# A change to a kernel

A Trainium2 kernel in raw Bass. Each change is traced through the code before it is run; then its result is given, and at the end why.

## The inputs

From the reference program:

~~~python
D_MODEL = 1024
BATCH = 1
SEQ = 256
DEPTH = 2
N_MIXERS = 2
Q_BLOCK = 128
ROPE_THETA = 10000.0
NORM_EPS = 1e-6
DIFF_HEAD_DIM = 64
DIFF_HEADS = D_MODEL // (2 * DIFF_HEAD_DIM)
DIFF_QK_WIDTH = DIFF_HEADS * 2 * DIFF_HEAD_DIM
DIFF_V_DIM = 2 * DIFF_HEAD_DIM
DIFF_V_WIDTH = DIFF_HEADS * DIFF_V_DIM
MLA_NOPE = 128
MLA_ROPE = 64
MLA_QK_DIM = MLA_NOPE + MLA_ROPE
MLA_V = 128
MLA_HEADS = D_MODEL // MLA_V
MLA_Q_LORA = 3 * D_MODEL // 8
MLA_KV_LORA = D_MODEL // 4
MLA_A_WIDTH = MLA_Q_LORA + MLA_KV_LORA + MLA_ROPE
N_GROUPS = 8
EXPERTS_PER_GROUP = 8
N_EXPERTS = N_GROUPS * EXPERTS_PER_GROUP
TOP_K = 2
EXPERT_FF = D_MODEL // 4
DEPTH_2 = 1
HEAD_DIM = 64
N_HEADS_SWA = D_MODEL // (2 * HEAD_DIM)
N_KV_SWA = max(1, N_HEADS_SWA // 4)
N_HEADS_FOX = D_MODEL // (2 * HEAD_DIM)
WINDOW = 128
BLOCK = 128
D_FF = ((8 * D_MODEL // 3 + 127) // 128) * 128
CONV_WIDTH = 3
EPS = 1e-6
NEG = -1e30
Q_A = N_HEADS_SWA * HEAD_DIM
KV_A = N_KV_SWA * HEAD_DIM
F_B = N_HEADS_FOX
def setup_inputs(seed=0):
    out = dict(first_inputs(seed))
    for name, value in second_inputs(seed + 1).items():
        if name != "x":
            out[name + "_2"] = value
    return out
def setup_inputs(seed=0):
    import zlib
    import numpy as np
    out = dict(_drawn_inputs(seed))
    spreads = {}
    factors = {'diff_lambda_k2': 4.106,
     'mla_q_a_norm': 5.603,
     'mla_kv_a_norm': 2.992,
     'mla_q_norm': 7.694,
     'mla_k_norm': 5.313,
     'moe_b_group': 3.882,
     'moe_b_expert': 3.93,
     'b_ada_2': 3.371,
     'g_attn_2': 7.717,
     'b_f_2': 3.42,
     'sinks_2': 170.309,
     'g_mlp_2': 4.803,
     'conv_b_2': 8.0}
    for name, (base, spread) in spreads.items():
        noise = np.random.default_rng([zlib.crc32(name.encode()), seed]).standard_normal(out[name].shape)
        drawn = base * np.exp(spread * noise) if base else spread * noise
        out[name] = __import__('jax').numpy.asarray(drawn.astype(out[name].dtype))
    for name, factor in factors.items():
        out[name] = (out[name] * factor).astype(out[name].dtype)
    return out
~~~

## The kernel

This version passes the check below. Parts that the changes do not touch are left out, as marked.

~~~python
import math
from contextlib import ExitStack
import numpy as np
import concourse.bass as bass
from concourse import mybir
ALU = mybir.AluOpType
ACT = mybir.ActivationFunctionType
F32 = mybir.dt.float32
I32 = mybir.dt.int32
AX = mybir.AxisListType.X
P = 128
S = 256
TT = S // P
D = 1024
DC = D // P
# ... lines 16 to 18 left out
NB = 512
RING = 12
UNIT = 2048
# ... lines 22 to 36 left out
HEADS = 8
ROT = 64
MLA_Q, MLA_KV, MLA_QK, NOPE = 384, 256, 192, 128
# ... lines 40 to 44 left out
class Kind:
    def __init__(self, experts, cap):
        self.experts, self.cap, self.step = experts, cap, experts * (cap + 1)
# ... lines 48 to 73 left out
    diagonal, earlier = np.where(k <= q, q - k, FAR), np.where(q + P - k < WINDOW, q + P - k, FAR)
    dist = np.concatenate([diagonal, earlier, diagonal], 1)
    before = (np.arange(P)[:, None] < np.arange(P)[None, :]).astype(np.float32)
# ... lines 77 to 81 left out
def build(nc, t, out):
    with ExitStack() as ctx:
        def sb(name, shape, dt=F32):
            return ctx.enter_context(nc.sbuf_tensor(name, shape, dt))
        class Signal:
            def __init__(self, handle, base=0):
                self.sem, self.base = handle, base
# ... lines 89 to 93 left out
        def shared(kind, total):
            if kind not in counted_up:
                counted_up[kind] = [ctx.enter_context(nc.semaphore(kind)), 0]
            signal = Signal(*counted_up[kind])
            counted_up[kind][1] += total
            return signal
# ... lines 100 to 103 left out
        A = sb("A", [P, 8192])
# ... lines 105 to 113 left out
        ident, ones, before = at["ident"], at["ones"], at["before"]
# ... lines 115 to 139 left out
        modrow = sb("modrow", [P, NB])
# ... lines 141 to 143 left out
        bank = [ctx.enter_context(nc.psum_tensor(f"bank{i}", [P, NB], F32)) for i in range(8)]
# ... lines 145 to 147 left out
        unit_done = sem("unit_done")
        dve_step, pool_step = sem("dve_step"), sem("pool_step")
        class Steps:
            def __init__(self, signal):
                self.count_sem, self.n, self.eng = signal, 0, None
# ... lines 153 to 164 left out
        def plan(view, src):
            cursor[0] += 1
            return take((cursor[0] - 1) % RING, view, src)
        def plan_experts():
            base = len(units)
            from_ring = [(cursor[0] + k) % RING for k in range(RING)]
            first = [RING + 2, RING + 3, RING, RING + 1] + from_ring[0:11] + [RING + 4, RING + 5, RING + 6, from_ring[11]]
# ... lines 172 to 176 left out
        def slot(u):
            s = units[u][2]
            if s < RING:
                return ring[:, s, :]
            s -= RING
            return BC[:, s * UNIT:(s + 1) * UNIT] if s < IN_BC else A[:, (s - IN_BC) * UNIT:(s - IN_BC + 1) * UNIT]
        def load_unit(sp, u):
            view, src, s, nth, earlier = units[u]
            if earlier is not None:
                sp.wait_ge(*unit_done(earlier + 1))
            sp.dma_start(view(slot(u)), src).then_inc(unit_full[s].sem, 16)
# ... lines 188 to 191 left out
        def norm_stage(tile_ready, gain, shift=None, extra=(), late_root=False):
            st = Stage()
# ... lines 194 to 276 left out
        def keep_warm(pe, b, width, times=1):
            for _ in range(times):
                nc.tensor.matmul(bank[b][:, 0:width], ident, konst[:, P:P + width], start=True, stop=True)
        class OutStage:
            def __init__(self, blocks, add_to, heads_norm=None, gain=None):
                self.blocks, self.add_to, self.heads_norm, self.gain = blocks, add_to, heads_norm, gain
                self.summed, self.added = shared("block_summed", 2), shared("block_added", 2 * TT)
                self.turned = shared("turn_done", 4)
                self.out_v, self.out_a = shared("turn_out_v", TT), shared("turn_out_a", TT)
# ... lines 286 to 320 left out
            def product(self, pe, n):
                for u, view, cn, _ in self.blocks[n][1]:
# ... lines 323 to 328 left out
                    i.then_inc(unit_done.sem, 1)
            def add(self, dve, tt, n):
                if tt == 0:
                    dve.wait_ge(*self.summed(n + 1))
                else:
                    dve.wait_ge(*unit_done(self.blocks[n][1][-1][0] + 1))
                self.add_to(tt, n, bank[2 * (1 - tt) + n][:, :]).then_inc(self.added.sem, 1)
            def ready(self, eng, tt):
                eng.wait_ge(*self.added(2 * (tt + 1)))
            def tensor(self, pe, i, heads_ready):
                if self.heads_norm:
                    if i == HEADS - 1:
                        self.turn_heads(pe, 0, 0, heads_ready)
                    if i == HEADS + 2:
                        self.turn_heads(pe, 0, 1, heads_ready)
                    counts = (2, 2, 0, 2, 2, 2, 1, 1)
                else:
                    if i == HEADS:
                        self.turn_heads(pe, 0, 0, heads_ready)
                        self.turn_heads(pe, 0, 1, heads_ready)
                    counts = (0, 2, 2, 2, 2, 2, 2, 2)
                if i >= HEADS:
                    self.pieces(pe, sum(counts[:i - HEADS]), sum(counts[:i - HEADS + 1]))
                if i == 2 * HEADS - 1:
                    self.turn_heads(pe, 1, 0, heads_ready)
                    self.left = sum(counts)
# ... lines 355 to 357 left out
            def scalar(self, act, i):
                if i == (HEADS - 1 if self.heads_norm else HEADS):
                    self.evac_heads(act, 0, 0)
                if i == 2 * HEADS - 1:
                    self.evac_heads(act, 1, 0)
# ... lines 363 to 376 left out
        def project_stage(name, ready, lhs, blocks, evac, fold=None, sbanks=(0, 1, 2, 3), turn_next=None, parted=None):
            st = Stage()
            copied = shared("product_copied", TT * len(blocks))
# ... lines 380 to 383 left out
            def tensor(pe):
                for n, (w, parts) in enumerate(blocks):
                    if n >= 2:
                        pe.wait_ge(*copied(2 * (n - 1)))
                    total = sum(p[2] for p in parts)
                    for tiles in ([(0,), (1,)] if n == 0 else [(0, 1)]):
                        if n == 0:
                            ready(pe, tiles[0])
                        seen = 0
                        for u, view, cn, keep in parts:
                            split = parted if parted and n == 0 and tiles[0] == 0 and seen == 0 else None
                            if split:
                                pe.wait_ge(*split(16))
                            else:
                                unit_here(pe, u)
                            for tt in tiles:
                                for c in range(cn):
                                    if split and c == cn // 2:
                                        unit_here(pe, u)
                                    if turn_next and n == 0 and tt == 0 and seen + c == total - 2:
                                        turn_next(pe)
                                    i = nc.tensor.matmul(ps(n, tt)[:, 0:w], lhs(seen + c, tt), view(slot(u))[:, c, :],
                                                         start=(seen + c == 0), stop=(seen + c == total - 1))
                            seen += cn
                            if tiles[-1] == 1:
                                i.then_inc((unit_done if not keep else kept[0]).sem, 1)
# ... lines 410 to 416 left out
            def block_ready(eng, n):
                if n in kept_of:
                    eng.wait_ge(*kept[0](kept_of[n]))
                else:
                    eng.wait_ge(*unit_done(last_unit(n) + 1))
            def drain(eng):
                for n, (w, parts) in enumerate(blocks):
                    block_ready(eng, n)
                    for tt in range(TT):
                        evac(eng, n, tt, ps(n, tt)[:, 0:w]).then_inc(copied.sem, 1)
                    if fold:
                        fold(eng, n)
            st.tensor, st.drain, st.copied = tensor, drain, copied
            return st
        def square_units(w, ncols, order="(p c)", kc=DC, per=4, col0=0, nb=NB):
            src = w.rearrange("(p c) n -> p c n", c=kc) if order == "(p c)" else w.rearrange("(c p) n -> p c n", p=P)
            blocks = []
            for n0 in range(0, ncols, nb):
                wd = min(nb, ncols - n0)
                parts = []
                for c0 in range(0, kc, per):
                    cn = min(per, kc - c0)
                    def view(a, wd=wd, cn=cn):
                        return a[:, 0:cn * wd].rearrange("p (c n) -> p c n", c=cn)
                    u = plan(view, src[:, c0:c0 + cn, col0 + n0:col0 + n0 + wd])
                    parts.append((u, view, cn, False))
                blocks.append((wd, parts))
            return blocks
        def turn_stage(name, ready, jobs, scalar_only=False, fill_ready=None, banks=(4, 5),
                       beside=None):
            st = Stage()
            fills = [jobs[i:i + 2] for i in range(0, len(jobs), 2)]
            by_scalar = [scalar_only or f % 2 == 1 for f in range(len(fills))]
            turned, out_v, out_a = (shared("turn_done", len(fills)), shared("turn_out_v", by_scalar.count(False)),
                                    shared("turn_out_a", by_scalar.count(True)))
            def left(eng, f):
                (eng.wait_ge(*(out_a if by_scalar[f] else out_v)(by_scalar[0:f + 1].count(by_scalar[f]))))
            def tensor(pe):
                ready(pe)
                for f, fill in enumerate(fills):
                    if beside:
                        beside(pe, f)
                    if f >= len(banks):
                        left(pe, f - len(banks))
                    if fill_ready:
                        fill_ready(pe, f)
                    for k, (src, w, dst, scale) in enumerate(fill):
                        for tt in range(TT):
                            i = nc.tensor.transpose(bank[banks[f % len(banks)]][0:w, k * S + tt * P:k * S + (tt + 1) * P],
                                                    src(tt), ident)
                    i.then_inc(turned.sem, 1)
            def evac(eng, scalar):
                for f, fill in enumerate(fills):
# ... lines 470 to 472 left out
                    for k, (src, w, dst, scale) in enumerate(fill):
                        ps = bank[banks[f % len(banks)]][0:w, k * S:(k + 1) * S]
                        if scalar and scale is not None:
                            i = nc.scalar.activation(dst, ps, ACT.Identity, scale=scale)
                        elif scalar:
                            i = nc.scalar.activation(dst, ps, ACT.Copy)
                        elif scale is not None:
                            i = nc.vector.tensor_scalar(dst, ps, scale, None, ALU.mult)
                        else:
                            i = nc.vector.tensor_copy(dst, ps)
                    i.then_inc((out_a if scalar else out_v).sem, 1)
            def vector(dve):
                evac(dve, False)
            def scalar(act):
                evac(act, True)
# ... lines 488 to 494 stand in the diff
                            turned_in=pT, heads_ready=None, beside=None):
            st = Stage()
            items = TT * HEADS
            maps = len(heads[0][0])
            outs = 1 if mix else maps
            scored, masked, maxed = (shared("head_scored", maps * items), shared("head_masked", maps * items),
                                     shared("head_maxed", TT * sink))
            exped, mixed, turned = (shared("head_exped", items), shared("head_mixed", items if mix else 0),
                                    shared("head_turned", items))
            copied, summed, stored = (shared("head_copied", items), shared("head_summed", items),
                                      shared("head_stored", items))
# ... lines 506 to 513 left out
            def tensor(pe):
                ready(pe)
                def score(i):
# ... lines 517 to 519 left out
                    if beside:
                        beside.keys_ready(pe, i)
                    for m in range(maps):
                        pairs = heads[h][0][m]
# ... lines 524 to 527 left out
                def turn(i):
                    tt, h, w = place(i)
                    pe.wait_ge(*(mixed if mix else exped)(i + 1))
                    if i >= 1:
                        pe.wait_ge(*copied(i))
                    for m in range(outs):
                        for j in range(tt + 1):
                            x = nc.tensor.transpose(turn_bank[:, m * w + j * P:m * w + (j + 1) * P],
                                                    SC[:, i % 3, m, j * P:(j + 1) * P], ident)
                    x.then_inc(turned.sem, 1)
                def sum_v(i):
                    tt, h, w = place(i)
                    pe.wait_ge(*copied(i + 1))
                    if i >= 1:
                        pe.wait_ge(*stored(i))
                    dv_w = P // outs
                    for m in range(outs):
                        for j in range(tt + 1):
                            x = nc.tensor.matmul(out_bank[:, m * dv_w:(m + 1) * dv_w],
                                                 turned_p[:, i % 3, m * w + j * P:m * w + (j + 1) * P], heads[h][1](j, m),
# ... lines 548 to 550 left out
                    score(i)
                if filler:
                    filler.tensor(pe, 0)
                if beside:
                    beside.tensor(pe, 0)
                for i in range(items):
                    turn(i)
                    if i + ahead < items:
# ... lines 559 to 565 stand in the diff
                    out.tensor(pe, i, heads_out)
                    sum_v(i)
                out.tensor_end(pe, heads_out)
            def heads_out(eng, tt, g):
                if heads_ready:
                    heads_ready(eng, tt, g)
                else:
                    eng.wait_ge(*stored(HEADS * tt + 4 * g + 4))
            def vector(dve):
# ... lines 575 to 590 left out
                def weigh(i):
# ... lines 592 to 595 left out
                    if i >= 3:
                        dve.wait_ge(*stored(i - 2))
                    dv.done(nc.vector.reciprocal(rden[:, i % 3, 0:maps], den[:, i % 3, 0:maps]))
                    if mix:
# ... lines 600 to 605 left out
                def store(i):
# ... lines 607 to 615 left out
                    x.then_inc(stored.sem, 1)
# ... lines 617 to 631 left out
            def scalar(act):
                def exps(i):
                    tt, h, w = place(i)
                    if h < sink:
                        act.wait_ge(*maxed(sink * tt + h + 1))
                    for m in range(maps):
                        if h >= sink:
                            act.wait_ge(*masked(maps * i + m + 1))
                        x = nc.scalar.activation(SC[:, i % 3, m, 0:w], SC[:, i % 3, m, 0:w], ACT.Exp, scale=-1.0,
                                                 bias=nmax[:, i % 3, m:m + 1], accum_out=den[:, i % 3, m:m + 1])
                    if h < sink:
                        x = nc.scalar.activation(dsink[:, i % 3, :], dsink[:, i % 3, :], ACT.Exp)
                    x.then_inc(exped.sem, 1)
                def copy(i):
                    tt, h, w = place(i)
                    act.wait_ge(*turned(i + 1))
                    if i >= 3:
                        act.wait_ge(*summed(i - 2))
                    nc.scalar.activation(turned_p[:, i % 3, 0:outs * w], turn_bank[:, 0:outs * w],
                                         ACT.Copy).then_inc(copied.sem, 1)
                exps(0)
                exps(1)
                for i in range(items):
                    copy(i)
                    if i + 2 < items:
                        exps(i + 2)
                    if filler and i < HEADS:
                        filler.scalar(act, i)
                    if beside:
                        beside.scalar(act, i)
                    if squares and i >= 1:
                        act.wait_ge(*stored(i))
                        squares(act, i - 1)
                    out.scalar(act, i)
                if squares:
                    act.wait_ge(*stored(items))
                    squares(act, items - 1)
            def done(eng):
                eng.wait_ge(*stored(items))
# ... lines 671 to 712 left out
        first = sem("first")
# ... lines 714 to 723 left out
        n1 = norm_stage(lambda eng, tt: eng.wait_ge(*x_in[tt](16 * (2 - tt))), gains[:, 0, 0, :], extra=[(first, N_FIRST)],
# ... lines 725 to 758 left out
        def copy_qkv(eng, n, tt, ps):
            n1.have_root(eng)
            dst = qk_rows[:, tt, n * NB:(n + 1) * NB] if n < 4 else v_rows[:, tt, (n - 4) * NB:(n - 3) * NB]
            return nc.scalar.activation(dst, ps, ACT.Copy, scale=n1.rstd[:, tt:tt + 1])
        p1_sq, p1_ss, p1_rs = shared("head_sq", 8), shared("head_ss", 8), shared("head_rs", 8)
        sq1 = hn[:, 0, :].rearrange("p (b n) -> p b n", b=2)
        rot1 = hn[:, 1, :].rearrange("p (b n) -> p b n", b=2)
        def square_qk(act, n):
            if n >= 4:
                return
            for tt in range(TT):
                j = 2 * n + tt
                act.wait_ge(*p1.copied(j + 1))
                if j >= 2:
                    act.wait_ge(*p1_ss(j - 1))
                nc.scalar.activation(sq1[:, j % 2, :], qk_rows[:, tt, n * NB:(n + 1) * NB], ACT.Square).then_inc(p1_sq.sem, 1)
# ... lines 775 to 785 left out
        def rope_vector(dve):
            for n in range(4):
                for tt in range(TT):
                    j = 2 * n + tt
                    x = qk_rows[:, tt, n * NB:(n + 1) * NB].rearrange("p (g d) -> p g d", d=ROT)
# ... lines 791 to 805 left out
                po.done(nc.gpsimd.tensor_scalar(stat[:, 96:104], stat[:, a:a + 8], 1.0 / ROT, EPS, ALU.mult, ALU.add))
                nc.gpsimd.tensor_tensor(stat[:, b:b + 8], stat[:, 96:104], half[:, 0:8], ALU.pow).then_inc(p1_rs.sem, 1)
        qkT = BC[:, 0:8192].rearrange("p (j s) -> p j s", s=S)
        jobs = []
        for h in range(HEADS):
            for qk in range(2):
                jobs.append((lambda tt, c0=qk * D + h * P: qk_rows[:, tt, c0:c0 + P], P, qkT[:, 2 * h + qk, :], None))
        def t1_ready(pe):
            pe.wait_ge(*p1_qk(1))
        t1 = turn_stage("t1", t1_ready, jobs)
        class Conditioning:
            def __init__(self, g0, g1, heads, at_bank):
                self.bank = bank[at_bank]
                w = t["w_ada_2"].rearrange("(p c) n -> p c n", c=DC)
                total = g1 - g0
                self.jobs = [[] for _ in range(heads)]
                self.copied = shared("mod_copied", total)
                self.stored = shared("mod_stored", 16 * total)
                self.total, self.g0 = total, g0
                for k in range(total * DC):
                    g, c = g0 + k // DC, k % DC
                    u = plan(lambda a: a, w[:, c, g * UNIT:(g + 1) * UNIT])
                    self.jobs[k * heads // (total * DC)].append((g, c, u))
            def tensor(self, pe, h):
                for g, c, u in self.jobs[h]:
                    if c == 0 and g > self.g0:
                        pe.wait_ge(*self.copied(g - self.g0))
                    unit_here(pe, u)
                    for q in range(4):
                        i = nc.tensor.matmul(self.bank[32 * q:32 * q + 32, :], cond_c[:, c:c + 1].broadcast_to([P, 32]),
                                             slot(u)[:, q * NB:(q + 1) * NB], start=(c == 0), stop=(c == DC - 1))
                    i.then_inc(unit_done.sem, 1)
            def scalar(self, act, h):
                for g, c, u in self.jobs[h]:
                    if c < DC - 1:
                        continue
                    j = g - self.g0
                    act.wait_ge(*unit_done(u + 1))
                    if g > 0:
                        act.wait_ge(*self.stored(16 * j))
                    nc.scalar.activation(modrow[:, :], self.bank[:, :], ACT.Copy).then_inc(self.copied.sem, 1)
                    act.wait_ge(*self.copied(j + 1))
                    act.dma_start(mod_dram[g * UNIT:(g + 1) * UNIT].rearrange("(q n) -> q n", q=4),
                                  modrow[0:P:32, :]).then_inc(self.stored.sem, 16)
            def bank_read(self, eng):
                eng.wait_ge(*self.copied(self.total))
            def ready(self, eng):
                eng.wait_ge(*self.stored(16 * self.total))
        class KeepWarm:
            def tensor(self, pe, h):
                keep_warm(pe, 1, NB)
            def bank_read(self, pe):
                pass
            def scalar(self, act, h):
                pass
        cond1 = Conditioning(0, 1, HEADS, 3)
        def diff_head(h):
            def part(m):
                a, b = m * ROT, (m + 1) * ROT
                return [(lambda tt: qkT[a:b, 2 * h, tt * P:(tt + 1) * P], lambda k0, k1: qkT[a:b, 2 * h + 1, k0:k1])]
            return [part(0), part(1)], lambda kt, m: v_rows[:, kt, h * P:(h + 1) * P]
        n_sq, n_rs, n_out = shared("sum_sq", TT * HEADS), shared("sum_rs", TT * HEADS), shared("sum_out", 4)
        sub_sq = BC[:, 9728:9728 + 2 * P].rearrange("p (t d) -> p t d", t=2)
        def a1_ready(pe):
            t1.ready(pe)
            pe.wait_ge(*set_up(1))
            pe.wait_ge(*p1.copied(12))
        def causal_bias(i, m, dve):
# ... lines 874 to 880 left out
        def sub_norm(dve, tt, g):
            first = HEADS * tt + 4 * g
            dve.wait_ge(*n_rs(first + 4))
            o = hn[:, tt, 4 * g * P:(4 * g + 4) * P].rearrange("p (h d) -> p h d", d=P)
            nc.vector.tensor_tensor(o, o, stat[:, 80 + first:84 + first].unsqueeze(2).broadcast_to([P, 4, P]),
# ... lines 886 to 892 left out
        def add_x(tt, n, ps):
            xs = X[:, tt, n * NB:(n + 1) * NB]
# ... lines 895 to 897 left out
        o1 = OutStage(square_units(t["diff_w_out"][0], D, order="(c p)"), add_x, sub_norm, subln)
        a1 = attention_stage("a1", a1_ready, [diff_head(h) for h in range(HEADS)], ROT ** -0.5, causal_bias, o1,
                             filler=cond1, mix=True, squares=sub_squares,
                             heads_ready=lambda eng, tt, g: eng.wait_ge(*n_out(2 * tt + g + 1)))
        def moe(layer, name, x_ready, x_free, rows_free, slots_free, filler, after_norm=None):
            st = Stage()
            nrm = norm_stage(x_ready, gains[:, 1, layer, :], late_root=True)
            st.norm = nrm
            gain = gains[:, 1, layer, :]
            table_in, logits, gexp, gexp_in = (shared("table_in", 48), shared("logits", 1), shared("gexp", 2),
                                               shared("gexp_in", 1))
            picked, counted, ranked = shared("picked", 1), shared("counted", 2), shared("ranked", 1)
            rank_spread, ordered = shared("rank_spread", 1), shared("ordered", 1)
            diagonal, replicated, overflow = shared("diagonal", 1), shared("replicated", 1), shared("overflow", 1)
            one_hot, gathered = shared("one_hot", BLOCKS), shared("gathered", 2 * BLOCKS)
            tokens_v, tokens_a = shared("tokens_v", BLOCKS), shared("tokens_a", BLOCKS)
            exped, hid_ready, h_turned = (shared("gate_exped", BLOCKS), shared("hid_ready", BLOCKS),
# ... lines 915 to 990 left out
            def tensor(pe):
# ... lines 992 to 1060 left out
                def block(b, m, kind, following, i=None):
                    n, u0 = kind.experts, base + m
                    def here(u):
                        s, nth = units[u][2:4]
                        pe.wait_ge(*unit_full[s](16 * nth if i is None else i * (16 * LOOPED) + 16 * nth))
# ... lines 1066 to 1068 left out
                    for part in range(2):
                        for q in range(n):
                            here(u0 + part * n + q)
                        next(g).then_inc(unit_done.sem, n)
# ... lines 1073 to 1094 left out
                    next(g).then_inc(unit_done.sem, n)
# ... lines 1096 to 1151 left out
            def vector(dve):
# ... lines 1153 to 1266 left out
                def block(b, m, kind, following, i=None):
# ... lines 1268 to 1272 left out
                    if following is not None:
# ... lines 1274 to 1277 left out
                        make_hot(pair_iota if following is PAIR else quad_iota, col_now, P, wait).then_inc(one_hot.sem, 1)
# ... lines 1279 to 1290 left out
                    else:
                        wait(nc.vector.tensor_scalar(row_now, pair_row if kind is PAIR else quad_row, float(first_col(b)),
# ... lines 1293 to 1297 left out
                    nc.vector.tensor_copy(yrow[:, 0:NB], SIDE[0][:, :]).then_inc(rows_v.sem, 1)
# ... lines 1299 to 1303 left out
                with dve.If(over > 0):
# ... lines 1305 to 1324 left out
                    with dve.Fori(0, E) as e:
                        with dve.Fori(0, WINDOWS) as k:
# ... lines 1327 to 1343 left out
                            nc.vector.tensor_copy(f_rows_at[:, NB:D], SIDE[1][0:CAP, :]).then_inc(f_rows.sem, 1)
            def scalar(act):
                for tt in range(TT):
                    act.wait_ge(*nrm.rooted(tt + 1))
                    nc.scalar.activation(tokens_by_channel[:, tt, :, :], X[:, tt, :].rearrange("p (j c) -> p c j", c=DC),
                                         ACT.Copy, scale=nrm.rstd[:, tt:tt + 1]).then_inc(hn_ready.sem, 1)
# ... lines 1350 to 1352 left out
                nc.scalar.activation(stat[:, 9:10], half[:, 0:1], ACT.Copy).then_inc(f_down.sem, 1)
# ... lines 1354 to 1362 left out
                def block(b, m, kind, following, i=None):
# ... lines 1364 to 1372 left out
                    nc.scalar.activation(yrow[:, NB:D], SIDE[1][:, :], ACT.Copy).then_inc(rows_a.sem, 1)
# ... lines 1374 to 1386 left out
            def sync(sp):
                def load(m, w, expert, i=None):
                    u = base + m
                    s, earlier = units[u][2], units[u][4]
                    if earlier is not None:
                        sp.wait_ge(*unit_done(earlier + 1 if i is None else i * (12 * PER) + (earlier + 1)))
                    expert_src = w[bass.ds(expert, 1), :, :].rearrange("e (p c) n -> p (e c n)", p=P)
                    sp.dma_start(slot(u), expert_src).then_inc(unit_full[s].sem, 16)
# ... lines 1395 to 1460 left out
        n2 = norm_stage(m1.ready, gains[:, 0, 1, :], late_root=True)
        A_WIDTH = MLA_Q + MLA_KV + ROT
        def copy_a(eng, n, tt, ps):
            n2.have_root(eng)
            return nc.scalar.activation(hn[:, tt, n * NB:n * NB + ps.shape[1]], ps, ACT.Copy, scale=n2.rstd[:, tt:tt + 1])
        pe_zeroed = sem("pe_zeroed")
        a_sq, a_rs = shared("sum_sq", 4), shared("sum_rs", 2)
        a_parts = [(0, MLA_Q), (MLA_Q, MLA_Q + MLA_KV)]
        def latent_scalar(act, k):
            a, b = a_parts[k]
            act.wait_ge(*pa.copied(2 * k + 2))
# ... lines 1472 to 1474 left out
        pa = project_stage("pa", n2.tile, hT_lhs, square_units(t["mla_w_a"][0], A_WIDTH), copy_a, latent_scalar,
# ... lines 1476 to 1484 left out
        t3 = turn_stage("t3", lambda pe: pe.wait_ge(*pa.copied(2)),
# ... lines 1486 to 1488 left out
                        fill_ready=lambda pe, f: pe.wait_ge(*pa.copied(2 if f == 0 else 4)))
        q_l = A[:, 0:3072].rearrange("p (t h d) -> p t h d", t=TT, h=HEADS)
        k_l = A[:, 3072:6144].rearrange("p (t h d) -> p t h d", t=TT, h=HEADS)
        v_l = A[:, 6144:8192].rearrange("p (t h d) -> p t h d", t=TT, h=HEADS)
        def copy_q(eng, n, tt, ps):
            eng.wait_ge(*a_rs(1))
            return nc.scalar.activation(q_l[:, tt, 2 * n:2 * n + 2, :], ps.rearrange("p (h d) -> p h d", h=2), ACT.Copy,
                                        scale=stat[:, 448 + tt:449 + tt])
        def copy_kv(eng, n, tt, ps):
# ... lines 1498 to 1500 left out
            nc.scalar.activation(k_l[:, tt, 2 * n:2 * n + 2, 0:NOPE], kv[:, :, 0:NOPE], ACT.Copy, scale=r)
            return nc.scalar.activation(v_l[:, tt, 2 * n:2 * n + 2, :], kv[:, :, NOPE:], ACT.Copy, scale=r)
        pq = project_stage("pq", lambda pe, tt: t3.ready(pe), lambda c, tt: cT[:, c, tt * P:(tt + 1) * P],
                           square_units(t["mla_w_qb"][0], 1536, kc=3, per=3, nb=2 * MLA_QK), copy_q,
                           lambda act, n: heads_scalar(act, (2 * n, 2 * n + 1)))
        kv_src = t["mla_w_kvb"][0].rearrange("(p c) n -> p c n", c=2)
        kv_blocks = []
        for n in range(2):
            u = plan(lambda a: a.rearrange("p (c n) -> p c n", c=2), kv_src[:, :, n * 1024:(n + 1) * 1024])
            for hf in range(2):
                kv_blocks.append((NB, [(u, lambda a, hf=hf: a.rearrange("p (c n) -> p c n", c=2)[:, :, hf * NB:(hf + 1) * NB],
# ... lines 1512 to 1517 stand in the diff
                   for n in range(4) for tt in range(TT)]
        L_HEADS = 2
        l_spare = (hn[:, :, :].rearrange("p t d -> p (t d)"), hT[:, :, :].rearrange("p c s -> p (c s)"))
        def l_squares(j):
            return l_spare[j % 2][:, 0:L_HEADS * MLA_QK].rearrange("p (h d) -> p h d", h=L_HEADS)
        def heads_scalar(act, items):
            for j in items:
                x, qk, tt = l_items[j]
                act.wait_ge(*l_pe(2))
                act.wait_ge(*(pkv if qk else pq).copied(j % 8 // 2 * 2 + 2))
# ... lines 1528 to 1530 left out
        pkv = project_stage("pkv", q_left, lambda c, tt: cT[:, 3 + c, tt * P:(tt + 1) * P], kv_blocks, copy_kv,
                            lambda act, n: heads_scalar(act, (8 + 2 * n, 9 + 2 * n)))
        def heads_gpsimd(pool):
            for j in range(len(l_items)):
# ... lines 1535 to 1537 left out
                po.done(nc.gpsimd.tensor_scalar(mean, stat[:, a:a + n], 1.0 / MLA_QK, EPS, ALU.mult, ALU.add))
                nc.gpsimd.tensor_tensor(stat[:, b:b + n], mean, half[:, 0:n], ALU.pow).then_inc(l_rs.sem, 1)
        def heads_vector(dve):
            for tt in range(TT):
                nc.vector.tensor_copy(k_l[:, tt, :, NOPE:], hn[:, tt, MLA_Q + MLA_KV:A_WIDTH].unsqueeze(1)
# ... lines 1543 to 1564 left out
        peT = BC[:, 16 * S:32 * S].rearrange("p (h k s) -> p h k s", h=HEADS, k=2)
        def l_turn(name, x, k, **how):
            jobs = []
            for h in range(HEADS):
                jobs.append((lambda tt, h=h: x[:, tt, h, 0:NOPE], P, nopeT[:, h, k, :], mla_gain[:, 5 + k:6 + k]))
                jobs.append((lambda tt, h=h: x[:, tt, h, NOPE:], ROT, peT[0:ROT, h, k, :], None))
            return turn_stage(name, lambda pe: pe.wait_ge(*l_qk(8 * k + 8)), jobs, **how)
        def condition(pe, first, last):
# ... lines 1573 to 1588 stand in the diff
            nc.gpsimd.memset(BC[ROT:P, 16 * S:32 * S], 0.0).then_inc(pe_zeroed.sem, 1)
        def l_turned(pe):
            pe.wait_ge(*pe_zeroed(1))
            t4q.ready(pe)
            t4k.ready(pe)
        def latent_head(h):
# ... lines 1595 to 1612 stand in the diff
            t4k.ready(eng)
        first_half_2, second_half_2 = scored_by(a2, 1, HEADS + 3), scored_by(a2, 1, 2 * HEADS - 1)
        m2 = moe(1, "m2", o2.ready, a2.ready, rows_turned,
                 [(m, rows_turned) for m in range(4, 12)] +
                 [(0, first_half_2), (2, first_half_2), (1, second_half_2), (3, second_half_2)], KeepWarm(), lambda pool: conditioning_gpsimd(pool))
        m2_units = (m2_base, m2_base + 3 * E)
        mod_in, mod_ready = sem("mod_in"), sem("mod_ready")
        b_cols = stat[:, 256:288].rearrange("p (k c) -> p k c", k=4)
        MOD = (0, 1, 3, 4)
        def conditioning_gpsimd(pool):
            cond3.ready(pool)
            for k, m in enumerate(MOD):
                pool.dma_start(modc[:, k, :], mod_dram[m * D:(m + 1) * D].rearrange("(p c) -> p c", c=DC)
                               ).then_inc(mod_in.sem, 16)
                pool.dma_start(b_cols[:, k, :], t["b_ada_2"][m * D:(m + 1) * D].rearrange("(p c) -> p c", c=DC)
                               ).then_inc(mod_in.sem, 16)
# ... lines 1629 to 1636 left out
        n3 = norm_stage(m2.ready, modc[:, 1, :], shift=modc[:, 0, :], extra=[(mod_ready, 1)])
# ... lines 1638 to 1642 left out
        def z_unit(col):
            return plan(wide_unit, in_src[:, :, col:col + 2 * P])
        z_blocks = square_units(t["w_in_2"], 264, col0=VB + 2 * P)
        z_blocks.append((2 * P, [(z_unit(VB), wide_unit, DC, False)]))
        kv_unit = z_unit(KA)
        z_blocks.append((P, [(kv_unit, lambda a: wide_unit(a)[:, :, P:], DC, True)]))
        z_at = (VB + 2 * P, VB, VA)
        def copy_z(eng, n, tt, ps):
            return nc.scalar.activation(z[:, tt, z_at[n]:z_at[n] + ps.shape[1]], ps, ACT.Copy)
# ... lines 1652 to 1660 left out
        def channel_block(pe, f, b):
            u = turned_units[f]
            unit_here(pe, u)
            w = wide_unit(slot(u))
# ... lines 1665 to 1667 left out
            if f == 0 or b == 1:
                i.then_inc(unit_done.sem, 1)
        def channels_tensor(pe):
            for f in range(5):
                if f < 4:
                    pe.wait_ge(*pz.copied(4 if f < 2 else 6))
# ... lines 1674 to 1680 left out
            def tensor(self, pe, i):
                if i < 4:
                    f = 5 + i // 2
                    if i % 2 == 0:
                        z_left(pe, f - 4 if f == 5 else 4)
                    channel_block(pe, f, i % 2)
                elif i < HEADS:
                    keep_warm(pe, 3, 2 * P)
            def scalar(self, act, i):
                if i == 0:
                    channels_evac(act, 5)
# ... lines 1692 to 1700 left out
        def channels_evac(eng, f):
            eng.wait_ge(*unit_done(turned_units[f] + 1))
# ... lines 1703 to 1729 left out
        def forget_vector(dve):
            dve.wait_ge(*pz.copied(2))
# ... lines 1732 to 1776 left out
        def z_ready(pe):
            pe.wait_ge(*pz.copied(6))
# ... lines 1779 to 1781 left out
        SWA_PAIRS = HEADS // 2
        def head_pair(h):
            k0 = h // 2 if h < SWA_PAIRS else 2 + h - SWA_PAIRS
# ... lines 1785 to 1822 left out
        def gate_gpsimd(pool, k):
            m = (2, 5)[k]
            pool.dma_start(gate_rows[k], mod_dram[m * D:(m + 1) * D].partition_broadcast(P)).then_inc(gate_in[k].sem, 16)
            pool.dma_start(gate_bias[k], t["b_ada_2"][m * D:(m + 1) * D].partition_broadcast(P)).then_inc(gate_in[k].sem, 16)
# ... lines 1827 to 1868 left out
        def mlp_tensor(pe):
# ... lines 1870 to 1889 left out
            for n in range(2 * PAIRS):
# ... lines 1891 to 1896 left out
                i.then_inc(unit_done.sem, 1)
# ... lines 1898 to 1912 left out
        def mlp_scalar(act):
            for j in range(PAIRS):
                for h in range(2):
                    n = 2 * j + h
                    act.wait_ge(*unit_done(up_units[j][h] + 1))
                    if j >= 2:
                        act.wait_ge(*raw_used(n - 3))
                    nc.scalar.activation(raw[:, j % 2, h, :], bank[n % 4][:, :], ACT.Copy).then_inc(raw_copied.sem, 1)
# ... lines 1921 to 1959 left out
        last_sq, last_rs, result = shared("sum_sq", 2), shared("sum_rs", 2), sem("result")
# ... lines 1961 to 2014 left out
        def _(act):
            act.dma_start(ident, t["constants"][:, 0:P]).then_inc(x_in[0].sem, 16)
# ... lines 2017 to 2029 left out
            pkv.drain(act)
# ... lines 2031 to 2045 left out
        def _(dve):
            dv.eng = dve
            nc.vector.memset(pT[:, 0:NB], 0.0).then_inc(cleared.sem, 1)
# ... lines 2049 to 2060 left out
            t4k.vector(dve)
            a2.vector(dve)
            close_vector_late(dve, o2, m2.norm)
# ... lines 2064 to 2072 left out
        def _(pe):
            pe.wait_ge(*cleared(1))
            def multiply_cleared():
                nc.tensor.matmul(bank[3][:, :], pT[:, 0:P], pT[:, 0:NB], start=True, stop=True)
            for _ in range(2):
                multiply_cleared()
            n1.turn(pe, 0)
            multiply_cleared()
            p1.tensor(pe)
            t1.tensor(pe)
            a1.tensor(pe)
            close_tensor(pe, o1, m1.norm)
            m1.tensor(pe)
# ... lines 2086 to 2096 stand in the diff
            close_tensor_short(pe, m2, n3)
            pz.tensor(pe)
            channels_tensor(pe)
            a3.tensor(pe)
            close_tensor(pe, o3, n4)
            mlp_tensor(pe)
INPUTS = ["x", "attn_norm", "ffn_norm", "diff_w_in", "diff_q_norm", "diff_k_norm", "diff_lambda_q1",
          "diff_lambda_k1", "diff_lambda_q2", "diff_lambda_k2", "diff_subln", "diff_w_out", "mla_w_a",
          "mla_q_a_norm", "mla_kv_a_norm", "mla_w_qb", "mla_w_kvb", "mla_q_norm", "mla_k_norm", "mla_w_out",
# ... lines 2106 to 2108 left out
def kernel(**inputs):
# ... lines 2110 to 2120 left out
    out = nc.dram_tensor("out_0", (1, S, D), F32, kind="ExternalOutput").ap()
# ... lines 2122 to 2124 left out
~~~

## The check

Each version is built for the chip and then run in the instruction-level simulator with its race detector on. The run must end, and the outputs must be finite and agree with the reference within bounds. A version can fail by a data race, a semaphore race, a deadlock, NaN or inf, wrong values, a read of memory that it has not written, or a refusal by the build. The simulator fills memory that was never written with NaN and refuses most reads of bytes that still belong to an earlier tile.

## Change 1, to the kernel above

~~~diff
--- before.py
+++ after.py
@@ -488,7 +488,7 @@
             def done(eng):
                 eng.wait_ge(*out_v(by_scalar.count(False)))
                 eng.wait_ge(*out_a(by_scalar.count(True)))
-            st.tensor, st.vector, st.scalar, st.ready = tensor, vector, scalar, done
+            st.tensor, st.vector, st.scalar, st.ready, st.left = tensor, vector, scalar, done, left
             return st
         SC = BC[:, 8192:8192 + 6 * S].rearrange("p (b m s) -> p b m s", b=3, m=2)
         def attention_stage(name, ready, heads, scale, bias, out, filler=None, mix=False, sink=0, squares=None,
@@ -559,7 +559,7 @@
                         score(i + ahead)
                     if filler and i + 1 < HEADS:
                         filler.tensor(pe, i + 1)
-                    if filler and i == (HEADS + 2 if mix else HEADS):
+                    if filler and i == HEADS + 2:
                         filler.bank_read(pe)
                     if beside:
                         beside.tensor(pe, i + 1)
@@ -1512,6 +1512,16 @@
                                         2, hf == 0)]))
         def q_left(pe, tt):
             pe.wait_ge(*pq.copied(8))
+        cond3 = Conditioning(2, 3, 8, 7)
+        class BesideScores:
+            def tensor(self, pe, i):
+                if i < 2:
+                    cond3.tensor(pe, 6 + i)
+            def bank_read(self, pe):
+                cond3.bank_read(pe)
+            def scalar(self, act, i):
+                if i == 3:
+                    cond3.scalar(act, 7)
         l_sq, l_ss, l_rs = shared("head_sq", 16), shared("head_ss", 16), shared("head_rs", 16)
         l_pe, l_qk = sem("l_pe"), sem("l_qk")
         l_items = [(x[:, tt, 2 * n:2 * n + 2, :], qk, tt) for qk, x in enumerate((q_l, k_l))
@@ -1573,16 +1583,15 @@
             for h in range(first, last):
                 cond3.tensor(pe, h)
         def beside_queries(pe, f):
-            if f == 2:
-                pe.wait_ge(*pkv.copied(8))
-                condition(pe, 0, 4)
+            if f == 3:
+                condition(pe, 1, 4)
         def beside_keys(pe, f):
             if f == 0:
-                condition(pe, 4, 6)
-            if f == 2:
-                t4q.ready(pe)
-        t4q = l_turn("t4q", q_l, 0, scalar_only=True, beside=beside_queries)
-        t4k = l_turn("t4k", k_l, 1, banks=(6, 7, 4, 5), beside=beside_keys)
+                condition(pe, 4, 5)
+            if f < 3:
+                t4q.left(pe, 5 + f)
+        t4q = l_turn("t4q", q_l, 0, scalar_only=True, banks=(4, 5, 6), beside=beside_queries)
+        t4k = l_turn("t4k", k_l, 1, banks=(6, 4, 5), beside=beside_keys)
         def rotary_zero_gpsimd(pool):
             m1.ready(pool, 1)
             pool.wait_ge(*n2.rooted(TT))
@@ -1595,18 +1604,9 @@
             pairs = [(lambda tt, x=x: x[:, h, 0, tt * P:(tt + 1) * P], lambda k0, k1, x=x: x[:, h, 1, k0:k1])
                      for x in (nopeT, peT)]
             return [pairs], lambda kt, m: v_l[:, kt, h, :]
-        cond3 = Conditioning(2, 3, 8, 3)
-        class Stored:
-            def tensor(self, pe, i):
-                pass
-            def bank_read(self, pe):
-                cond3.bank_read(pe)
-            def scalar(self, act, i):
-                if i == 2:
-                    cond3.scalar(act, 7)
         o2 = OutStage(square_units(t["mla_w_out"][0], D, order="(c p)"), add_x)
         a2 = attention_stage("a2", l_turned, [latent_head(h) for h in range(HEADS)], MLA_QK ** -0.5, causal_bias, o2,
-                             filler=Stored())
+                             filler=BesideScores())
         m2_base = len(units)
         def rows_turned(eng):
             t4q.ready(eng)
@@ -2086,11 +2086,12 @@
             close_tensor_short(pe, m1, n2)
             pa.tensor(pe)
             t3.tensor(pe)
+            condition(pe, 0, 1)
             pq.tensor(pe)
             pkv.tensor(pe)
             t4q.tensor(pe)
             t4k.tensor(pe)
-            condition(pe, 6, 8)
+            condition(pe, 5, 6)
             a2.tensor(pe)
             close_tensor(pe, o2, m2.norm)
             m2.tensor(pe)
~~~

### Trace

1. Hunks in diff order.
   - `turn_stage` exports `left`.
   - `attention_stage`: `filler.bank_read(pe)` moves from i=8 to i=10 when `mix` is false.
   - `cond3 = Conditioning(2, 3, 8, 7)` is created earlier and uses bank 7 in place of 3. `BesideScores` issues heads 6 and 7 from a2, and its scalar part runs at i=3.
   - `beside_queries` issues heads 1 to 3 at f=3 and drops the `pkv.copied(8)` wait. `beside_keys` issues head 4 at f=0 and waits `t4q.left(5+f)` for f below 3. t4q uses banks (4,5,6); t4k uses (6,4,5).
   - The old `cond3` and `Stored` go; a2 takes `BesideScores()`.
   - The PE body adds `condition(pe, 0, 1)` between t3 and pq. The last call becomes `condition(pe, 5, 6)`.

2. Exported `left`: `by_scalar[0:f+1].count(by_scalar[f])` is f+1 for a `scalar_only` stage, so `t4q.left(pe, k)` waits for `out_a(k+1)`. The name exists on every turn stage, and t4q is built before any call of `beside_keys`. Sound.

3. Banks of the turns. Sixteen jobs make 8 fills. t4q fills 0..7 use banks 4,5,6,4,5,6,4,5. Inside t4q, fill 3 waits left(0), and so on to fill 7 waiting left(4). t4k fill 0 uses bank 6, last held by t4q fill 5, and waits left(5). Fill 1 uses bank 4 and waits left(6); fill 2 uses bank 5 and waits left(7). From fill 3 on, t4k's own `left(eng, f - 3)` applies. The reuse matches exactly.

4. Is every head of cond3 issued once? Heads 0 | 1,2,3 | 4 | 5 | 6,7. `jobs[k * 8 // 8]` holds one (g, c, u) per head, c=0..7, so the starting head comes first and `stop` falls on c=7. All eight are present in order within the group.

5. Bank 7 during that group. pq and pkv show the default `sbanks=(0, 1, 2, 3)` except where arguments are left out; t4q and t4k no longer name 7. The score, turn and output banks of a2 are on omitted lines, so exclusivity of bank 7 cannot be fully settled there. Removing `pkv.copied(8)` was tied to bank 3 being a projection bank; with bank 7 that tie is gone.

6. Does moving the constructor change the unit numbering? `plan` is called in construction order. Between new and old positions stand `l_items`, `pkv = project_stage(...)`, the rotary helpers and the turn stages, none of which plans a unit in the printed lines. Let U be the first pq unit. `square_units(..., 1536, kc=3, per=3, nb=384)` gives 4 blocks of one unit: U..U+3. The kv loop plans two: U+4, U+5. cond3 then has U+6..U+13, as before. Numbers are unchanged.

7. Does the PE still finish units in numeric order? `unit_done` is one counter, and its users wait for `unit_done(u + 1)`: the wait means "unit u is done" only if increments come in the order of u. After pa and t3 the counter stands at U. Then the new `condition(pe, 0, 1)` runs:
   - `unit_here(pe, u)` for u=U+6,
   - four matmuls into bank 7,
   - `i.then_inc(unit_done.sem, 1)`.
   The counter becomes U+1 while unit U has not been touched.

8. Could that block on a load instead? U+6 was planned on the ring of 12, so its slot's earlier ring user lies about 12 plans back. pa has 704 columns in blocks of 512 and 192, two units each, thus U-4..U-1; the earlier user lies before pa, in units already consumed. The load can be issued, and no hang follows from this line.

9. What uses the early increment? pq drains on ScalarE with
   `block_ready`: `eng.wait_ge(*unit_done(last_unit(n) + 1))`.
   For n=0 this is `unit_done(U+1)`. The counter already holds U+1 through the bank 7 matmul. ScalarE may then execute `copy_q` on `ps(0, 0)`, an ACTIVATE reading 384 columns of PSUM. PE's pq block 0 matmuls to that bank come after the increment.

10. Does something else hold the copy back? `copy_q` has `eng.wait_ge(*a_rs(1))`, a GpSimd count derived from pa's squares; it predates pq and says nothing about pq's matmuls. pq's `ready` is a PE wait on t3, which orders PE after ScalarE's turning work, not ScalarE after PE. `copied` is incremented by ScalarE itself. Nothing closes it for n=0.

11. Middle and last trips. Block 1 waits U+2, reached by block 0's last matmul; block 2 waits U+3, reached by block 1's. Block 3 waits U+4, reached when block 2 ends, while block 3's matmuls (two tiles, 3 accumulation steps each) still run. So each copy is released one block early. The PE-side wait `copied(2 * (n - 1))` guards bank reuse only. ScalarE reads the bank and quadrants that TensorE is writing, which the Trainium skill's PSUM page calls a collision between the two engines, and names a guard by bank and quadrant as the requirement.

12. The ring suffers as well. A loader waits `unit_done(earlier + 1)`. For a successor of slot U this is U+1, so a DMA could overwrite pq's weights before PE reads them. The second half of each kv unit is also released early, since U+4 is reported by pq block 3. Only after kv does the count U+7 agree with the units used.

13. Remaining places. Heads 1..7 follow kv, so counts from U+7 on are in order. ScalarE's `cond3.scalar(act, 7)` at i=3 waits `unit_done(U+14)`, met by the head 7 issued after `turn(0)`. PE's `bank_read` at i=10 follows that copy at i=3; no cycle shows.

14. Forecast: the turn-bank rotation and group order hold, and bank 7 is only partly visible. The certain fault is the out-of-order use of unit U+6: ScalarE's wait for pq block 0 is satisfied before that block's matmuls, leaving PSUM read and write unordered on every schedule. Stale or wrong values would follow, but the detector should meet the unordered access first. All increments come from PE in program order, so this is a memory race rather than an ambiguous semaphore.

Verdict before the run: it fails with a data race (chance of passing: 4 in 100).

### Result

The version failed with a data race.

~~~text
PsumBankConflict: PSUM bank conflict (core 0): Activation READ(bank0) and the earlier PE WRITE(bank0) both use PSUM bank 0, partitions 0-31, and nothing orders them: the earlier instruction is PE instruction #2102 and engine Activation is only synchronized with PE instructions through #2099.
Prior Instruction I-7376 :  PE Matmult out=[dt.float32@bank0_set:[[512, 128], [1, 384]]] in=[dt.float32@ring_set+19200:[[24576, 128], [1, 384]], dt.float32@BC_set+8704:[[10240, 128], [1, 128]]] start_tensor_calc=False stop_tensor_calc=True tile_size=(128, 128) tile_position=(0, 0) 
Current Instruction I-2667 : ACT Activation wait:S[sum_rs]>=17 out=[dt.float32@A_set:[[8192, 128], [1, 384]]] in=[dt.float32@bank0_set:[[512, 128], [1, 384]], 0, dt.float32@stat_set+448:[[512, 128], [1, 1]], 0] func=ActivationFunctionType.Copy  update:S[product_copied]++1
~~~

## Trying a fix

Steps 7 and 9 found it: PE #2102 is the stopping 384-column matmul in bank0, while Activation, past sum_rs>=17, is ordered only through #2099. The call condition(pe, 0, 1) must count after pq and both kv units; any slot before pkv ends breaks unit order.

~~~diff
--- before.py
+++ after.py
@@ -2087,7 +2087,7 @@
             pa.tensor(pe)
             t3.tensor(pe)
-            condition(pe, 0, 1)
             pq.tensor(pe)
             pkv.tensor(pe)
+            condition(pe, 0, 1)
             t4q.tensor(pe)
             t4k.tensor(pe)
~~~

Unit_done now rises through U+3 in pq, U+4 and U+5 in pkv, then U+6 to U+13 over heads 0 to 7, so copies and ring loads wait for their own units. Head 0 still precedes heads 1 to 3, and all eight remain in one group. The remaining risk is bank 7: the score, turn and output banks of a2 stand on left-out lines, and a second fault may hide there. Chance of passing: 77 in 100.

The patched version passed the check.

By the code, head 0 after `pkv.tensor(pe)` gives ScalarE and the ring loads the counts of their own units, and the passing run agrees with that; the patched version was not run on a chip. The patch cures the fault and adds no wait. It gives up the matmuls between t3 and pq, and keeps bank 7, the turn banks and the other heads, none of which a run tested alone. The bank 7 risk rested on left-out lines; this check found no fault there.

## Why change 1 failed

The deciding rule comes from the code: `unit_done(u + 1)` means that unit u is done only if PE increments in unit order. The kernel before the change kept that order by issuing all of cond3 after `pkv.tensor(pe)`.

A chip would be harmed (not run): ScalarE can copy bank 0 before or during pq's matmuls, the collision that step 11 describes, and a colliding read mostly returns wrong data.

The trace in hindsight. The forecast was right, by the real cause. Steps 7 and 9 decided it, and both hold. The unit numbers of step 6 and the head counts of step 13 hold on recount. Step 10 called `a_rs(1)` a GpSimd count from pa's squares, which rests on left-out lines; the message shows that wait and still no order between the pair, so it does not help. Step 5 left bank 7 open. The failing run stopped before a2 and said nothing of it, and the patched version passed with bank 7 in use. The early ring release in step 12 was never reported by a run; the patched version lacks it, since every cond3 matmul follows pkv.

To carry over. When work that increments a shared in-order completion counter is moved, earlier or later, past other such work on its engine, compare the plan order of the units with the new issue order, and check every wait of the form `unit_done(u + 1)` for the units whose place in the issue order changes.
